# A change to a kernel

A Trainium2 kernel in Tile for eight cores. Each change is traced through the code before it is run; then its result is given, and at the end why.

## The inputs

From the reference program:

~~~python
D_MODEL = 1024
BATCH = 1
SEQ = 128
DEPTH = 2
DEC_BATCH = 1
DEC_SEQ = 256
PAST_LEN = 128
GRID_W = 64
N_EVEN = (DEPTH + 1) // 2
N_ODD = DEPTH // 2
D_CONV = D_MODEL // 2
CONV_W = 3
MLA_HEADS = 8
NOPE_DIM = 64
ROPE_DIM = 32
V_DIM = (D_MODEL // 2) // MLA_HEADS
QK_DIM = NOPE_DIM + ROPE_DIM
Q_RANK = 3 * D_MODEL // 8
KV_RANK = D_MODEL // 4
AX_FREQS = ROPE_DIM // 4
ROPE_BASE = 10000.0
Q_BLOCK = 128
EV_SPLITS = [D_CONV, 2 * D_CONV, 3 * D_CONV, 3 * D_CONV + Q_RANK, 3 * D_CONV + Q_RANK + KV_RANK]
EV_IN = 3 * D_CONV + Q_RANK + KV_RANK + ROPE_DIM
EV_MIX = D_CONV + MLA_HEADS * V_DIM
CHUNK = 128
D_GM = D_MODEL
GM_GROUPS = 8
GM_CH = D_GM // GM_GROUPS
N_EXPERTS = 16
N_GROUPS = 4
EXP_PER_GROUP = N_EXPERTS // N_GROUPS
TOP_K = 2
D_EXPERT = D_MODEL // 4
EPS = 1e-6
kernel_name = "hybrid_flow_prefix_conv_mla_gmlp_moe"
_drawn_inputs = setup_float32
def setup_float32(seed: int = 0) -> dict:
    key = jax.random.key(0)
    ks = iter(jax.random.split(key, 40))
    nrm = lambda shape, sc: jax.random.normal(next(ks), shape, jnp.float32) * sc
    D = D_MODEL
    return {
        "x_prompt": nrm((BATCH, SEQ, D), 1.0),
        "x_sample": nrm((DEC_BATCH, DEC_SEQ, D), 1.0),
        "cache_ckv": nrm((DEC_BATCH, N_EVEN, PAST_LEN, KV_RANK), 1.0),
        "cache_krope": nrm((DEC_BATCH, N_EVEN, PAST_LEN, ROPE_DIM), 1.0),
        "c": nrm((DEC_BATCH, D), 1.0),
        "c_ctx": nrm((D,), 1.0),
        "w_ada": nrm((DEPTH, D, 6 * D), 0.5 * D ** -0.5),
        "b_ada": nrm((DEPTH, 6 * D), 0.02),
        "g_mix": 1.0 + nrm((DEPTH, D), 0.02),
        "g_ffn": 1.0 + nrm((DEPTH, D), 0.02),
        "g_final": 1.0 + nrm((D,), 0.02),
        "ev_w_in": nrm((N_EVEN, D, EV_IN), D ** -0.5),
        "conv_w": nrm((N_EVEN, CONV_W, D_CONV), CONV_W ** -0.5),
        "q_norm_g": 1.0 + nrm((N_EVEN, Q_RANK), 0.02),
        "w_q_up": nrm((N_EVEN, Q_RANK, MLA_HEADS * QK_DIM), Q_RANK ** -0.5),
        "kv_norm_g": 1.0 + nrm((N_EVEN, KV_RANK), 0.02),
        "w_kv_up": nrm((N_EVEN, KV_RANK, MLA_HEADS * (NOPE_DIM + V_DIM)), KV_RANK ** -0.5),
        "ev_w_out": nrm((N_EVEN, EV_MIX, D), EV_MIX ** -0.5),
        "gm_w_in": nrm((N_ODD, D, 2 * D_GM), D ** -0.5),
        "gm_v_g": 1.0 + nrm((N_ODD, D_GM), 0.02),
        "gm_w_s": nrm((N_ODD, GM_GROUPS, CHUNK, CHUNK), CHUNK ** -0.5),
        "gm_b_s": 1.0 + nrm((N_ODD, GM_GROUPS, CHUNK), 0.02),
        "gm_w_out": nrm((N_ODD, D_GM, D), D_GM ** -0.5),
        "router_w": nrm((D, N_EXPERTS), D ** -0.5),
        "router_b": nrm((N_EXPERTS,), 0.01),
        "moe_w1": nrm((DEPTH, N_EXPERTS, D, D_EXPERT), D ** -0.5),
        "moe_w3": nrm((DEPTH, N_EXPERTS, D, D_EXPERT), D ** -0.5),
        "moe_w2": nrm((DEPTH, N_EXPERTS, D_EXPERT, D), D_EXPERT ** -0.5),
    }
def setup_float32(seed=0):
    import zlib
    import numpy as np
    out = dict(_drawn_inputs(seed))
    spreads = {}
    factors = {'cache_krope': 3.249,
     'g_final': 2.916,
     'q_norm_g': 8.0,
     'kv_norm_g': 3.053,
     'gm_v_g': 2.997,
     'gm_b_s': 3.735}
    for name, (base, spread) in spreads.items():
        noise = np.random.default_rng([zlib.crc32(name.encode()), seed]).standard_normal(out[name].shape)
        drawn = base * np.exp(spread * noise) if base else spread * noise
        out[name] = __import__('jax').numpy.asarray(drawn.astype(out[name].dtype))
    for name, factor in factors.items():
        out[name] = (out[name] * factor).astype(out[name].dtype)
    return out
def setup_inputs():
    return {k: jnp.asarray(v).astype(jnp.bfloat16) for k, v in setup_float32(0).items()}
~~~

## The kernel

This version passes the check below. Parts that the changes do not touch are left out, as marked.

~~~python
import numpy as np
from concourse import mybir
import concourse.bass as bass
BF = mybir.dt.bfloat16
F32 = mybir.dt.float32
HF = mybir.dt.float16
AF = mybir.ActivationFunctionType
OP = mybir.AluOpType
X = mybir.AxisListType.X
EPS = 1e-6
SC = 96.0 ** -0.5
C8 = ("core_a", "core_b", "hbm")
def input_shard_spec():
    return {
        "c": (None, C8),
        "c_ctx": (C8,),
        "w_ada": (None, C8, None),
        "conv_w": (None, None, C8),
        "w_kv_up": (None, None, C8),
        "gm_v_g": (None, C8),
        "gm_w_s": (None, C8, None, None),
        "gm_b_s": (None, C8, None),
# ... lines 23 to 41 left out
def kernel(tc, ins, outs):
    nc = tc.nc
    V, S, P, G, SP = nc.vector, nc.scalar, nc.tensor, nc.gpsimd, nc.sync
# ... lines 45 to 47 left out
    for a in range(4):
        for i in range(4):
            for j in range(4):
                tri[:, a * 16 + i * 4 + j] = 1.0 if j < i else 0.0
    tri_dram = nc.inline_tensor(tri, name="tri_table")
    eye_np = np.zeros((128, 192), np.float32)
# ... lines 54 to 69 left out
    def dep(inst, on):
        if on is not None:
            tc.add_manual_dep(
                inst.ins, on.ins.name,
                mybir.DependencyInfo(mybir.DependencyClass.Sync, mybir.DependencyReason.DATA),
                reason="order bulk load")
        return inst
    def after(inst, on):
        if on is not None:
            tc.add_manual_dep(
                inst.ins, on.ins.name,
                mybir.DependencyInfo(mybir.DependencyClass.NoSync, mybir.DependencyReason.DATA),
                reason="issue order")
        return inst
    def tables(name, on=None):
        return after(S.preload_act_table_set(name), on)
    with tc.sbuf_pool(name="sb", bufs=1) as sb, tc.sbuf_pool(name="wk", bufs=2) as wk, \
            tc.psum_pool(name="pa", bufs=4) as pa, tc.psum_pool(name="pb", bufs=2) as pb, \
            tc.psum_pool(name="pc", bufs=1) as pcp, \
            tc.manual_schedule(engines={
                mybir.EngineType.SP, mybir.EngineType.Pool, mybir.EngineType.PE,
                mybir.EngineType.DVE, mybir.EngineType.Activation}):
        def T(shape, dt, name, tag=None):
            return sb.tile(shape, dt, name=name, tag=tag or name)
        def PA(dt=F32, shape=(128, 384)):
            return pa.tile(list(shape), dt, tag="pa", name="pat")
        def PB(dt=F32, shape=(128, 384)):
            return pb.tile(list(shape), dt, tag="pb", name="pbt")
        cv = T([128, 2], BF, "cv")
        S.dma_start(out=cv[:, 1:2], in_=ins["c"][0].unsqueeze(1))
        G.dma_start(out=cv[:, 0:1], in_=ins["c_ctx"][:].unsqueeze(1))
        tables("natural_log_exp_and_others")
        eye = T([128, 192], F32, "eye")
        wada = [T([128, 6144], BF, "wada0", "wA"), None]
        for a, b in ((0, 768), (768, 2048)):
            SP.dma_start(out=wada[0][:, a:b], in_=ins["w_ada"][0, :, a:b])
        SP.dma_start(out=eye[:], in_=eye_dram[:])
        xo = T([48, 1024], BF, "xo")
        gid = G.partition_id()
        G.dma_start(out=xo[16:48, :], in_=ins["x_sample"][0, bass.ds(gid * 32, 32), :])
        G.dma_start(out=xo[0:16, :], in_=ins["x_prompt"][0, bass.ds(gid * 16, 16), :])
        ckc = T([128, 256], BF, "ckc")
        G.dma_start(out=ckc[:], in_=ins["cache_ckv"][0, 0])
        krc = T([128, 64], BF, "krc")
        G.dma_start(out=krc[:, 0:32], in_=ins["cache_krope"][0, 0])
        vrs = {}
        vrow = {}
        def vload(q, nm, ap, n):
            vrs[nm] = T([n, 128], BF, "vr_" + nm)
            q.dma_start(out=vrs[nm][:], in_=ap)
        br = T([96, 128], BF, "br")
        SP.dma_start(out=br[:], in_=ins["b_ada"].rearrange("l (k p) -> (l k) p", p=128))
        vload(SP, "g_mix", ins["g_mix"].rearrange("l (k p) -> (l k) p", p=128), 16)
        wi = T([128, 8, 672], BF, "wi", "wB")
        def load_win(lo, n, hs_, on=None):
            for h in hs_:
                dep(SP.dma_start(out=wi[:, 4 * h:4 * h + 4, lo:lo + n],
                             in_=ins["ev_w_in"][0, 512 * h:512 * h + 512, 1536 + lo:1536 + lo + n].rearrange("(k p) m -> p k m", p=128)), on if h == hs_[0] else None)
        load_win(384, 288, (0,))
        pid = SP.partition_id()
        load_win(384, 288, (1,))
        ropeo = T([128, 48], F32, "ropeo")
        def rsqrt(out, ssq, n):
            S.activation(out=out, in_=ssq, func=AF.Ln, scale=1.0 / n, bias=epst[0:out.shape[0], :])
            return S.activation(out=out, in_=out, func=AF.Exp, scale=-0.5)
        pay = [32, 64, 96]
        ada_s = [T([128, n], F32, "ada_s%d" % i) for i, n in enumerate(pay)]
        ada_r = [T([128, 8, n], F32, "ada_r%d" % i) for i, n in enumerate(pay)]
        md = [T([128, 48, 2], F32, "md%d" % l) for l in range(2)]
        kvs = T([128, 6, 48], HF, "kvs")
        kvr = T([128, 8, 6, 48], HF, "kvr")
        qs = T([128, 8, 48], F32, "qs")
        qr = T([128, 8, 48], F32, "qr")
        mix = [T([128, 8, 48], HF, "mix%d" % l, "mix") for l in range(2)]
        mixr = [T([128, 8, 48], HF, "mixr%d" % l) for l in range(2)]
        hs = [[T([128, 4, 48], HF, "hs%d%d" % (i, h)) for h in range(2)] for i in range(4)]
        hall = [[T([128, 8, 4, 48], HF, "hall%d%d" % (i, h)) for h in range(2)] for i in range(4)]
        cs = [T([16, 48], HF, "cs%d" % l) for l in range(2)]
        crv = [T([16, 8, 48], HF, "crv%d" % l) for l in range(2)]
        ys = [[None] * 4 for l in range(2)]
        yr = [[T([128, 8, 2, 48], HF, "yr%d%d" % (l, i)) for i in range(4)] for l in range(2)]
        sq_s = T([128, 3], F32, "sq_s")
# ... lines 152 to 155 left out
        with tc.collective(replica_groups=groups, shared_outs=[t[:] for t in shared], sems=28) as cc:
# ... lines 157 to 168 left out
            def send(out, in_, **kw):
                s = sems.pop(0)
                n = cc.remote_dma_broadcast_einops(out, in_, remote_sem=s, **kw)
                cc.wait_inc(s, n, acquire=[out])
                return cc.last_trigger
            def send_h(i):
                return [send(hall[i][h][:], hs[i][h][:], repeat="R p k c -> S p R k c") for h in range(2)]
            def flat(t):
                return t[:].rearrange("p k c -> p (k c)")
            def r8(ps):
                return ps.rearrange("p (r c) -> p r c", r=8)
            def split(hi, lo, src):
                a = S.copy(out=hi, in_=src)
                return a, V.tensor_tensor(out=lo, in0=src, in1=hi, op=OP.subtract)
            SEG = ((1, slice(16, 48), 32), (0, slice(0, 16), 16))
            zs = T([128, 384], BF, "zs")
            V.memset(zs[:], 0.0)
            def busy(n):
                ps = PB()
                for _ in range(n):
                    P.matmul(ps[:], lhsT=zs[:, 0:128], rhs=zs[:], start=True, stop=True)
            ce = T([128, 2], F32, "ce")
            S.activation(out=ce[:], in_=cv[:], func=AF.Exp, scale=-1.0)
            V.tensor_scalar(out=ce[:], in0=ce[:], scalar1=1.0, scalar2=None, op0=OP.add)
            V.reciprocal(out=ce[:], in_=ce[:])
            c32 = T([128, 2], F32, "c32")
            V.tensor_tensor(out=c32[:], in0=ce[:], in1=cv[:], op=OP.mult)
            cT = T([128, 2, 2], HF, "cT")
            V.tensor_copy(out=cT[:, 0, :], in_=c32[:])
            V.tensor_tensor(out=cT[:, 1, :], in0=c32[:], in1=cT[:, 0, :], op=OP.subtract)
            ident = T([128, 128], BF, "ident")
            V.tensor_copy(out=ident[:], in_=eye[:, 0:128])
            V.tensor_copy(out=idh[:], in_=eye[:, 0:128])
            def ada(i, l, b0, nb):
                pm = PB()
                for m in range(nb):
                    P.matmul(pm[:, 4 * m:4 * m + 4], lhsT=wada[l][:, (b0 + m) * 128:(b0 + m + 1) * 128],
                             rhs=cT[:].rearrange("p a b -> p (a b)"), start=True, stop=True)
                ada.red = V.tensor_reduce(out=ada_s[i][:].rearrange("p (m v) -> p m v", v=2),
                                          in_=pm[:, 0:4 * nb].rearrange("p (m h v) -> p m v h", h=2, v=2), axis=X, op=OP.add)
                return send(ada_r[i][:], ada_s[i][:], repeat="R p f -> S p R f")
            def ada_sum(i, l, b0, nb):
                m = md[l][:, b0:b0 + nb, :]
                V.tensor_reduce(out=m.rearrange("p m v -> p (m v)"), in_=ada_r[i][:].rearrange("p r f -> p f r"), axis=X, op=OP.add)
                V.tensor_tensor(out=m, in0=m, in1=bt[:, l * 48 + b0:l * 48 + b0 + nb].unsqueeze(2).broadcast_to([128, nb, 2]), op=OP.add)
            tr_a0 = ada(0, 0, 0, 16)
            xown = [T([128, 4, 48], F32, "xown%d" % h, "xA%d" % h) for h in range(2)]
            pxo = []
            for h in range(2):
                ps = PA()
                for k in range(4):
                    P.matmul(ps[:, k * 48:(k + 1) * 48], lhsT=xo[:, (4 * h + k) * 128:(4 * h + k + 1) * 128], rhs=ident[0:48, 0:48],
                             start=True, stop=True)
                pxo.append(ps)
            wkv = T([128, 2, 128], BF, "wkv")
            G.dma_start(out=wkv[:], in_=ins["w_kv_up"][0].rearrange("(k p) m -> p k m", p=128))
            vload(G, "kvg", ins["kv_norm_g"].rearrange("l (k p) -> (l k) p", p=128), 2)
            vload(G, "qg", ins["q_norm_g"].rearrange("l (k p) -> (l k) p", p=128), 3)
            cw = T([3, 64], BF, "cw")
            G.dma_start(out=cw[:], in_=ins["conv_w"][0])
            kr3 = krc[:].rearrange("p (o a h f) -> p o a h f", o=2, a=2, h=2)
            G.tensor_copy(out=kr3[:, 1, :, 0, :], in_=kr3[:, 0, :, 1, :])
            G.tensor_scalar(out=kr3[:, 1, :, 1, :], in0=kr3[:, 0, :, 0, :], scalar1=-1.0, scalar2=None, op0=OP.mult)
            def rstd_begin():
                return pcp.tile([128, 48], F32, tag="pc0", name="pss_")
            def sq_act(x, n):
                sq = wk.tile([128, 4, 48], HF, name="sqo")
                S.activation(out=sq[:, 0:n], in_=x, func=AF.Square)
                return sq
            def sq_mm(ps, sq, n0, n, total=8, tok=False):
                for k in range(n):
                    if tok:
                        P.matmul(ps[0:48, 0:1], lhsT=sq[:, k, :], rhs=ones[:, 0:1], start=(n0 + k == 0), stop=(n0 + k == total - 1))
                        continue
                    P.matmul(ps[:], lhsT=ones[:], rhs=sq[:, k, :], start=(n0 + k == 0), stop=(n0 + k == total - 1))
            def rstd_end(ps, n=1024):
                r = wk.tile([128, 48], F32, name="rso")
                rsqrt(r[:], ps[:], n)
                return r
            def tokbc(r, n=8):
                return r[:].unsqueeze(1).broadcast_to([128, n, 48])
            def k4c(ps, n=4):
                return ps.rearrange("p (k c) -> p k c", k=n)
            sqx = [sq_act(k4c(pxo[0][:, 0:192]), 4)]
            xb = wk.tile([128, 4, 48], HF, name="sqo")
            V.tensor_copy(out=flat(xb), in_=pxo[1][:, 0:192])
            V.tensor_tensor(out=xb[:], in0=xb[:], in1=xb[:], op=OP.mult)
            sqx.append(xb)
            psx = rstd_begin()
            for h in range(2):
                sq_mm(psx, sqx[h], 4 * h, 4)
            rx = rstd_end(psx)
            dep(SP.dma_start(out=ropeo[:], in_=rope_dram[bass.ds(pid, 1)].rearrange("o p c -> (o p) c")), ada.red)
            load_win(0, 384, (0, 1))
            wqr = T([128, 3, 768], BF, "wqr", "hid")
            for k in range(3):
                SP.dma_start(out=wqr[:, k], in_=ins["w_q_up"][0, k * 128:(k + 1) * 128, :])
            vt = T([128, 48], F32, "vt")
            bt = T([128, 96], F32, "bt")
            cwt = T([64, 3], F32, "cwt")
            def vmake(nms):
                c0 = vmake.n
                ps = PB()
                for nm in nms:
                    n = vrs[nm].shape[0]
                    vrow[nm] = (vmake.n, vmake.n + n)
                    P.matmul(ps[:, vmake.n:vmake.n + n], lhsT=vrs[nm][:], rhs=ident[0:n, 0:n], start=True, stop=True)
                    vmake.n += n
                V.tensor_copy(out=vt[:, c0:vmake.n], in_=ps[:, c0:vmake.n])
            vmake.n = 0
            def vec(nm, l=0, n=8):
                a, _ = vrow[nm]
                return vt[:, a + l * n:a + (l + 1) * n]
            pvr = PB()
            P.matmul(pvr[:, 128:224], lhsT=br[:], rhs=ident[0:96, 0:96], start=True, stop=True)
            V.tensor_copy(out=bt[:], in_=pvr[:, 128:224])
            vmake(["g_mix"])
            busy(9)
            def gains(l, kind, g, name):
                A = T([128, 8, 2], F32, name)
                V.scalar_tensor_tensor(out=A[:], in0=md[l][:, kind * 8:kind * 8 + 8, :], scalar=1.0,
                                       in1=vec(g, l).unsqueeze(2).broadcast_to([128, 8, 2]), op0=OP.add, op1=OP.mult)
                return A
            def widen(src, name):
                w = T([128, 8, 48], F32, name, name[:2])
                G.tensor_copy(out=w[:, :, 0:16], in_=src[:, :, 0:1].broadcast_to([128, 8, 16]))
                G.tensor_copy(out=w[:, :, 16:48], in_=src[:, :, 1:2].broadcast_to([128, 8, 32]))
                return w
            def mod(l, kind):
                return md[l][:, kind * 8:(kind + 1) * 8, :]
            xr = [T([128, 4, 48], F32, "xr%d" % h, "xa%d" % h) for h in range(2)]
            for h in range(2):
                V.tensor_tensor(out=xr[h][:], in0=k4c(pxo[h][:, 0:192]), in1=tokbc(rx, 4), op=OP.mult)
            ada_sum(0, 0, 0, 16)
            A0 = gains(0, 1, "g_mix", "A0m")
            h0 = [T([128, 4, 48], F32, "h0%d" % h, "h32%d" % h) for h in range(2)]
            h0l = [T([128, 4, 48], HF, "h0l%d" % h) for h in range(2)]
            for o in range(2):
                for j, sl, n in SEG:
                    for h in range(2):
                        kb = slice(4 * h, 4 * h + 4)
                        (V if j else G).tensor_tensor(
                            out=h0[h][:, :, sl], in0=(h0 if o else xr)[h][:, :, sl],
                            in1=(mod(0, 0) if o else A0[:])[:, kb, j:j + 1].broadcast_to([128, 4, n]), op=OP.add if o else OP.mult)
            for h in range(2):
                S.copy(out=hs[0][h][:], in_=h0[h][:])
            for h in range(2):
                hs_c = V.tensor_tensor(out=h0l[h][:], in0=h0[h][:], in1=hs[0][h][:], op=OP.subtract)
            send(hall[0][0][:], hs[0][0][:], repeat="R p k c -> S p R k c")
            for h in range(2):
                S.copy(out=flat(xown[h]), in_=pxo[h][:, 0:192])
            wr = T([128, 8, 64], BF, "wr")
            V.tensor_copy(out=wr[:].rearrange("p k (o f) -> p k o f", o=2), in_=wi[:, :, 640:672].unsqueeze(2).broadcast_to([128, 8, 2, 32]))
            def bulk(dst, src, on=None):
                dep(SP.dma_start(out=dst, in_=src), on)
            def proj2(ps, w, lo, n):
                for j, t in enumerate((hs[0], h0l)):
                    for k in range(8):
                        P.matmul(ps, lhsT=w[:, k, lo:lo + n], rhs=t[k // 4][:, k % 4, :], start=(j == 0 and k == 0), stop=(j == 1 and k == 7))
            pkv = PA()
            for m in range(2):
                proj2(pkv[:, m * 48:(m + 1) * 48], wi, 384 + m * 128, 128)
            sqk = sq_act(k4c(pkv[:, 0:96], 2), 2)
            pkr = PA()
            proj2(pkr[64:128, 0:48], wr, 0, 64)
            vmake(["kvg", "qg"])
            pskv = rstd_begin()
            sq_mm(pskv, sqk, 0, 2, 2)
            rkv = rstd_end(pskv, 256)
            pq = PA()
            for m in range(3):
                proj2(pq[:, m * 48:(m + 1) * 48], wi, m * 128, 128)
            wq = T([128, 24, 128], BF, "wq", "w13_1")
            wc = T([128, 8, 3, 64], BF, "wc", "wgu")
            def load_wc(i, on):
                bulk(wc[:, :, i, :], ins["ev_w_in"][0, :, bass.ds(pid * 64 + i * 512, 64)].rearrange("(k p) m -> p k m", p=128), on)
            load_wc(1, None)
            V.tensor_tensor(out=kv32[64:128, 2, :], in0=pkr[64:128, 0:48], in1=ropeo[64:128, :], op=OP.mult)
            kvg = vec("kvg", 0, 2)
            for j in range(2):
                V.scalar_tensor_tensor(out=kv32[:, j, :], in0=pkv[:, j * 48:(j + 1) * 48], scalar=kvg[:, j:j + 1], in1=rkv[:],
                                       op0=OP.mult, op1=OP.mult)
            S.copy(out=kvs[:, 0:3, :], in_=kv32[:])
            q32 = T([128, 3, 48], F32, "q32")
            V.tensor_tensor(out=q32[:], in0=k4c(pq[:, 0:144], 3),
                            in1=vec("qg", 0, 3).unsqueeze(2).broadcast_to([128, 3, 48]), op=OP.mult)
            kv_i = V.tensor_tensor(out=kvs[:, 3:6, :], in0=kv32[:], in1=kvs[:, 0:3, :], op=OP.subtract)
            tr_kv = send(kvr[:], kvs[:], repeat="R p f c -> S p R f c")
            send(hall[0][1][:], hs[0][1][:], repeat="R p k c -> S p R k c")
            qhl = T([128, 2, 3, 48], HF, "qhl")
            split(qhl[:, 0], qhl[:, 1], q32[:])
            sqq = sq_act(k4c(pq[:, 0:144], 3), 3)
            kT = T([128, 2, 512], HF, "kT")
            vv = T([128, 4, 64], HF, "vv")
            ckT = T([128, 2, 128], HF, "ckT")
            pck = PB()
            for k in range(2):
                P.matmul(pck[:, k * 128:(k + 1) * 128], lhsT=ckc[:, k * 128:(k + 1) * 128], rhs=ident[:], start=True, stop=True)
            S.copy(out=ckT[:].rearrange("p k c -> p (k c)"), in_=pck[:, 0:256])
            pck2 = pcp.tile([128, 384], F32, tag="pc1", name="pck2")
            P.matmul(pck2[64:128, 0:128], lhsT=krc[:], rhs=ident[:], start=True, stop=True)
            for k in range(2):
                P.matmul(pck2[0:64, 0:128], lhsT=wkv[:, k, 0:64], rhs=ckT[:, k, :], start=(k == 0), stop=(k == 1))
            S.copy(out=kT[:, 0, 384:512], in_=pck2[:, 0:128])
            for k in range(2):
                P.matmul(pck2[:, 128:192], lhsT=ckT[:, k, :], rhs=wkv[:, k, 64:128], start=(k == 0), stop=(k == 1))
            P.matmul(pck2[0:64, 192:195], lhsT=cw[:], rhs=ident[0:3, 0:3], start=True, stop=True)
            S.copy(out=vv[:, 3, :], in_=pck2[:, 128:192])
            for k in range(3):
                src = wqr[:, k].rearrange("p (h m) -> p h m", h=8)
                dst = wq[:, 8 * k:8 * k + 8]
                V.tensor_copy(out=dst[:, :, 0:96], in_=src)
                V.tensor_copy(out=dst[:, :, 96:128], in_=src[:, :, 64:96])
            V.tensor_tensor(out=kT[:, 1, 384:512], in0=pck2[:, 0:128], in1=kT[:, 0, 384:512], op=OP.subtract)
            V.tensor_copy(out=cwt[:], in_=pck2[0:64, 192:195])
            busy(3)
            pqu = PA()
            for h in range(8):
                for j in range(2):
                    for k in range(3):
                        P.matmul(pqu[:, h * 48:(h + 1) * 48], lhsT=wq[:, k * 8 + h, :], rhs=qhl[:, j, k, :],
                                 start=(j == 0 and k == 0), stop=(j == 1 and k == 2))
                if h == 1:
                    psq = rstd_begin()
                    sq_mm(psq, sqq, 0, 3, 3)
            rq = rstd_end(psq, 384)
            tq = T([128, 48], F32, "tq")
            V.tensor_tensor(out=tq[:], in0=rq[:], in1=ropeo[:], op=OP.mult)
            qf_i = V.tensor_tensor(out=qs[:], in0=pqu[:].rearrange("p (h c) -> p h c", h=8), in1=tokbc(tq), op=OP.mult)
            tr_q = send(qr[:], qs[:], rearrange="R p S h -> S p R h")
            load_wc(2, qf_i)
            load_wc(0, None)
            wo = [T([128, 8, 1024], BF, "wo0", "wo"), None]
            for i in range(4):
                bulk(wada[0][:, 2048 + 1024 * i:3072 + 1024 * i], ins["w_ada"][0, :, 2048 + 1024 * i:3072 + 1024 * i],
                     None)
            first = None
            for h in range(4):
                cols = slice(h * 256, (h + 1) * 256)
                for p in range(2):
                    bulk(wo[0][64 * p:64 * p + 64, :, cols],
                         ins["ev_w_out"][0, 512 * p:512 * p + 512, cols].rearrange("(k p) m -> p k m", p=64), first)
                    first = None
            for q, nm, ap, n in ((G, "g_ffn", ins["g_ffn"].rearrange("l (k p) -> (l k) p", p=128), 16),
                                 (G, "g_fin", ins["g_final"].rearrange("(k p) -> k p", p=128), 8),
                                 (G, "vg", ins["gm_v_g"][:, :], 1)):
                vload(q, nm, ap, n)
            rw = T([128, 8, 16], BF, "rw")
            G.dma_start(out=rw[:], in_=ins["router_w"].rearrange("(k p) e -> p k e", p=128))
            rb = T([48, 16], BF, "rb")
            G.dma_start(out=rb[:], in_=ins["router_b"][:].partition_broadcast(48))
            trit = T([48, 64], F32, "trit")
            G.dma_start(out=trit[:], in_=tri_dram[:])
            eself = T([16, 2, 128], F32, "eself", "bt_")
            G.dma_start(out=eself[:], in_=esel_dram[bass.ds(gid, 1)].rearrange("o e (a m) -> (o e) a m", a=2))
            w2 = [None] * 2
            w13t = [[None] * 2 for _ in range(2)]
            def load_moe13(l, e, on):
                t = T([128, 2, 8, 256], BF, "w13_%d%d" % (l, e), "w13_%d" % e)
                w13t[l][e] = t
                for h in range(2):
                    rows = slice(512 * h, 512 * h + 512)
                    for j, nm in ((0, "moe_w1"), (1, "moe_w3")):
                        bulk(t[:, j, 4 * h:4 * h + 4], ins[nm][l, e, rows].rearrange("(k p) f -> p k f", p=128), on)
                        on = None
            def load_moe2(l, on):
                w2[l] = T([128, 2, 2, 1024], BF, "w2_%d" % l, "wB")
                for e in range(2):
                    for h in range(2):
                        bulk(w2[l][:, e, h], ins["moe_w2"][l, e, h * 128:(h + 1) * 128, :], on)
                        on = None
            wcf = wc[:].rearrange("p k i c -> p k (i c)")
            def projc(i):
                ps = PA()
                for k in range(8):
                    P.matmul(r8(ps[0:64, :]), lhsT=wcf[:, k, i * 64:(i + 1) * 64], rhs=hall[0][k // 4][:, :, k % 4, :],
                             start=(k == 0), stop=(k == 7))
                return ps
            pk = PA()
            n = 0
            for j in range(2):
                for k in range(2):
                    P.matmul(r8(pk[0:64, :]), lhsT=wkv[:, k, 0:64], rhs=kvr[:, :, 3 * j + k, :], start=(n == 0), stop=(n == 3))
                    n += 1
            for j in range(2):
                P.matmul(r8(pk[64:128, :]), lhsT=sel[64:128, :], rhs=kvr[64:128, :, 3 * j + 2, :], start=(j == 0), stop=(j == 1))
            pvT = PB()
            n = 0
            for j in range(2):
                for k in range(2):
                    P.matmul(r8(pvT[0:64, :]), lhsT=wkv[:, k, 64:128], rhs=kvr[:, :, 3 * j + k, :], start=(n == 0), stop=(n == 3))
                    n += 1
            pcg = projc(1)
            cg = T([64, 384], F32, "cg", "sgt")
            qT = T([128, 2, 384], HF, "qT")
            qseg = ((slice(128, 384), slice(16, 48)), (slice(0, 128), slice(0, 16)))
            split(kT[:, 0, 0:384], kT[:, 1, 0:384], pk[:])
            for o, c in qseg:
                S.copy(out=r8(qT[:, 0, o]), in_=qr[:, :, c])
                V.tensor_tensor(out=r8(qT[:, 1, o]), in0=qr[:, :, c], in1=r8(qT[:, 0, o]), op=OP.subtract)
            vT = T([64, 384], HF, "vT")
            S.copy(out=r8(vT[:, 0:128]), in_=r8(pvT[0:64, :])[:, :, 0:16])
            S.copy(out=r8(vT[:, 128:384]), in_=r8(pvT[0:64, :])[:, :, 16:48])
            S.copy(out=cg[:], in_=pcg[0:64, :])
            po = pcp.tile([128, 384], F32, tag="pc1", name="po")
            psc = {}
            tiles = (1, 2, 0)
            nks = {0: 128, 1: 384, 2: 384}
            def score(t, pairs, n):
                pss = psc[t]
                for a, b in pairs:
                    ql = qT[:, a, t * 128:(t + 1) * 128]
                    kk = r8(kT[:, b, 0:384])
                    if t == 0:
                        P.matmul(r8(pss[:, 0:128]), lhsT=ql, rhs=kk[:, :, 0:16], start=(n == 0), stop=(n == 2))
                    else:
                        P.matmul(r8(pss[:, 0:256]), lhsT=ql, rhs=kk[:, :, 16:48], start=(n == 0), stop=(n == 2))
                    n += 1
            for t in tiles:
                psc[t] = PA()
            for t in (1, 2):
                for n, (a, b) in enumerate(((0, 0), (1, 0), (0, 1))):
                    P.matmul(psc[t][:, 256:384], lhsT=qT[:, a, t * 128:(t + 1) * 128], rhs=kT[:, b, 384:512],
                             start=(n == 0), stop=(n == 2))
                score(t, ((0, 0), (1, 0), (0, 1)), 0)
            score(0, ((0, 0), (1, 0), (0, 1)), 0)
            st = {}
            def sm_a(t):
                nk = nks[t]
                mx = wk.tile([128, 1], F32, name="mx")
                V.tensor_reduce(out=mx[:], in_=psc[t][:, 0:nk], axis=X, op=OP.max)
                nm = wk.tile([128, 1], F32, name="nm")
                V.tensor_scalar(out=nm[:], in0=mx[:], scalar1=-SC, scalar2=None, op0=OP.mult)
                pe = T([128, 384], HF, "pe%d" % t)
                sm = wk.tile([128, 1], F32, name="sm")
                S.activation(out=pe[:, 0:nk], in_=psc[t][:, 0:nk], func=AF.Exp, bias=nm[:], scale=SC, accum_out=sm[:])
                st[t] = [pe, sm]
            def sm_b(t):
                nk = nks[t]
                pe, sm = st[t]
                ri = wk.tile([128, 1], F32, name="ri")
                V.reciprocal(out=ri[:], in_=sm[:])
                V.tensor_scalar(out=pe[:, 0:nk], in0=pe[:, 0:nk], scalar1=ri[:], scalar2=None, op0=OP.mult)
                ppt = PB(HF, (128, 384))
                for j in range(nk // 128):
                    P.transpose(ppt[:, j * 128:(j + 1) * 128], pe[:, j * 128:(j + 1) * 128], idh[:])
                pT = T([128, 384], HF, "pT%d" % t)
                S.copy(out=pT[:, 0:nk], in_=ppt[:, 0:nk])
                st[t].append(pT)
            def sm_c(t):
                vt0 = 0 if t == 0 else 1
                nk = nks[t]
                for j in range(nk // 128):
                    P.matmul(po[64:128, t * 128:(t + 1) * 128], lhsT=vv[:, vt0 + j, :], rhs=st[t][2][:, j * 128:(j + 1) * 128],
                             start=(j == 0), stop=(j == nk // 128 - 1))
            pvi = projc(2)
            sm_a(1)
            sm_a(2)
            sm_a(0)
            pvv = PB(HF, (128, 3, 64))
            for t in range(3):
                P.transpose(pvv[:, t, :], vT[:, t * 128:(t + 1) * 128], idh[0:64, 0:64])
            sm_b(1)
            S.copy(out=vv[:, 0:3, :], in_=pvv[:])
            sm_b(2)
            pb_ = projc(0)
            for sl, o, m in ((slice(0, 16), 1, 128), (slice(16, 48), 131, 256)):
                V.tensor_tensor(out=r8(cvp[:, o:o + m]), in0=r8(pvi[0:64, :])[:, :, sl], in1=r8(cg[:])[:, :, sl], op=OP.mult)
            cy = T([64, 386], F32, "cy", "ug")
            S.activation(out=cy[:], in_=cvp[:, 0:386], func=AF.Copy, scale=cwt[:, 0:1])
            sm_b(0)
            sm_c(1)
            sm_c(2)
            sm_c(0)
            V.scalar_tensor_tensor(out=cy[:], in0=cvp[:, 1:387], scalar=cwt[:, 1:2], in1=cy[:], op0=OP.mult, op1=OP.add)
            V.scalar_tensor_tensor(out=cy[:], in0=cvp[:, 2:388], scalar=cwt[:, 2:3], in1=cy[:], op0=OP.mult, op1=OP.add)
            for sl, o, m in ((slice(0, 16), 0, 128), (slice(16, 48), 130, 256)):
                V.tensor_tensor(out=mix[0][0:64, :, sl], in0=r8(pb_[0:64, :])[:, :, sl], in1=r8(cy[:, o:o + m]), op=OP.mult)
            for sl, o, m in ((slice(16, 48), 128, 256), (slice(0, 16), 0, 128)):
                S.copy(out=mix[0][64:128, :, sl], in_=r8(po[64:128, o:o + m]))
            tr_m0 = send(mixr[0][:], mix[0][:], rearrange="R p S f -> S p R f")
            load_moe13(0, 0, tr_m0)
            ada(1, 0, 16, 32)
            busy(8)
            ada_sum(1, 0, 16, 32)
            vmake(["g_ffn", "g_fin", "vg"])
            g2 = widen(mod(0, 2), "g2_0")
            Af = widen(gains(0, 4, "g_ffn", "A0f"), "Af0")
# ... lines 557 to 601 left out
            def router(l, h32):
                pr = PB()
                for k in range(8):
                    P.matmul(pr[0:48, 0:16], lhsT=h32[k // 4][:, k % 4, :], rhs=rwf[:, k, :], start=(k == 0), stop=(k == 7))
                sg = wk.tile([48, 16], F32, name="sg")
# ... lines 607 to 610 left out
                se = wk.tile([48, 16], F32, name="se")
                V.tensor_tensor(out=se[:], in0=sg[:], in1=rbf[:], op=OP.add)
                s4 = se[:].rearrange("p (g e) -> p g e", e=4)
                pm = wk.tile([48, 4, 2], F32, name="pm")
                s22 = se[:].rearrange("p (g a b) -> p g a b", a=2, b=2)
                V.tensor_tensor(out=pm[:], in0=s22[:, :, :, 0], in1=s22[:, :, :, 1], op=OP.max)
                pa_ = wk.tile([48, 4, 2], F32, name="pa_")
                V.tensor_tensor(out=pa_[:], in0=s22[:, :, :, 0], in1=s22[:, :, :, 1], op=OP.add)
                t1 = wk.tile([48, 4], F32, name="t1")
                V.tensor_tensor(out=t1[:], in0=pm[:, :, 0], in1=pm[:, :, 1], op=OP.add)
                t2 = wk.tile([48, 4], F32, name="t2")
                V.tensor_reduce(out=t2[:], in_=pa_[:], axis=X, op=OP.max)
                gs = wk.tile([48, 4], F32, name="gs")
                V.tensor_tensor(out=gs[:], in0=t1[:], in1=t2[:], op=OP.max)
                def beaten(v, n, name):
# ... lines 626 to 628 left out
                    a = wk.tile(shp, F32, name="bt_a" + name)
                    b = wk.tile(shp, F32, name="bt_b" + name)
# ... lines 631 to 635 left out
                    r = wk.tile([48, n, 4], F32, name="bt_r" + name)
# ... lines 637 to 640 left out
                gm = wk.tile([48, 4], F32, name="gm")
                V.tensor_scalar(out=gm[:], in0=gr[:, 0, :], scalar1=0.5, scalar2=None, op0=OP.is_lt)
                w = wk.tile([48, 4, 4], F32, name="wsel")
# ... lines 644 to 646 left out
                den = wk.tile([48, 1], F32, name="den")
                V.tensor_reduce(out=den[:], in_=w[:].rearrange("p g e -> p (g e)"), axis=X, op=OP.add)
                V.reciprocal(out=den[:], in_=den[:])
                cw_ = wk.tile([48, 16], HF, name="cw_")
# ... lines 651 to 653 left out
            def moe(l, h32, last, post):
# ... lines 655 to 658 left out
                def flush():
                    for f, sa in pend:
                        V.tensor_tensor(out=hid[:, f, :], in0=sa[:], in1=pcb[f // 2][:], op=OP.mult)
                    del pend[:]
                pcb = []
                for f in range(4):
# ... lines 665 to 670 left out
                    for n, (ps, j, k) in enumerate(order):
                        P.matmul(r8(ps[:]), lhsT=wt[:, j, k, fs], rhs=ha[k // 4][:, :, k % 4, :], start=(k == 0), stop=(k == 7))
                        if f == 1 and n == 7:
                            pct = PB(HF, (16, 48))
                            P.transpose(pct[:], cw_[:], idh[0:48, 0:48])
                            V.tensor_copy(out=cs[l][:], in_=pct[:])
# ... lines 677 to 681 left out
                    if f == 2:
                        for e in range(2):
                            pe_ = pcp.tile([128, 384], F32, tag="pc%d" % e, name="pcb")
                            P.matmul(pe_[:], lhsT=esel[:, e, :], rhs=crv[l][:].rearrange("e r c -> e (r c)"), start=True, stop=True)
                            pcb.append(pe_)
                    if f >= 2:
# ... lines 688 to 690 left out
                def w2mm(d, js):
                    if d not in pd:
                        pd[d] = PA()
                    for j in js:
                        P.matmul(pd[d][:], lhsT=w2[l][:, j // 2, j % 2, d * 128:(d + 1) * 128], rhs=hid[:, j, :],
                                 start=(j == 0), stop=(j == 3))
# ... lines 697 to 699 left out
                for d in range(8):
                    q, o = d // 2, d % 2
                    if o == 0:
                        ys[l][q] = T([128, 8, 2, 48], HF, "ys%d%d" % (l, q), "ys%d" % q)
                    w2mm(d, (3,) if d < 3 else range(4))
                    yd, pr = ys[l][q][:, :, o, :], r8(pd[d][:])
                    if d < 7:
                        (V.tensor_copy if o else S.copy)(out=yd, in_=pr)
                    else:
                        S.copy(out=yd[:, 0:4], in_=pr[:, 0:4])
                        V.tensor_copy(out=yd[:, 4:8], in_=pr[:, 4:8])
                    if o == 1:
# ... lines 712 to 714 left out
            def moe_sum(l, xprev, gate, name, tok=False):
# ... lines 716 to 718 left out
                for i in range(4):
                    h, q = i // 2, i % 2
                    ps = PB()
                    for r in range(8):
                        P.matmul(ps[:, 0:96], lhsT=idh[:], rhs=yr[l][i][:, r].rearrange("p d c -> p (d c)"),
# ... lines 724 to 733 left out
            busy(8)
            h32, tr_h1 = modulated(x1, ps1, Af, Bf, 1, True)
            load_moe13(0, 1, tr_h1[1])
            esel = T([16, 2, 128], HF, "esel")
# ... lines 738 to 748 left out
            def loads1():
                wada[1] = T([128, 6144], BF, "wada1", "wA")
                for i in range(6):
                    bulk(wada[1][:, i * 1024:(i + 1) * 1024], ins["w_ada"][1, :, i * 1024:(i + 1) * 1024])
                load_moe2(0, None)
                SP.dma_start(out=wgv[:], in_=ins["gm_w_in"][0, :, bass.ds(pid * 128 + 1024, 128)].rearrange("(k p) m -> p k m", p=128))
                SP.dma_start(out=wgu[:], in_=ins["gm_w_in"][0, :, bass.ds(pid * 128, 128)].rearrange("(k p) m -> p k m", p=128))
                SP.dma_start(out=wsl[:], in_=ins["gm_w_s"][0, 0])
                SP.dma_start(out=bsb[:], in_=ins["gm_b_s"][0, 0].partition_broadcast(128))
                wo[1] = T([128, 8, 1024], BF, "wo1", "wo")
                for h in range(8):
                    bulk(wo[1][:, h], ins["gm_w_out"][0, h * 128:(h + 1) * 128, :])
            def post0():
                ada_sum(2, 1, 0, 48)
                m1["A1m"] = gains(1, 1, "g_mix", "A1m")
                m1["A1f"] = gains(1, 4, "g_ffn", "A1f")
                m1["Am"] = widen(m1["A1m"], "Am1")
                m1["Bm"] = widen(mod(1, 0), "Bm1")
# ... lines 767 to 775 left out
            h1 = hall[2]
            pst = PB(HF, (128, 384))
            for k in range(2):
                P.transpose(pst[:, k * 128:(k + 1) * 128], sk[:, k, :], idh[:])
            P.transpose(pst[:, 256:288], sk[64:96, 2, :], idh[64:96, 64:96])
            sto = T([128, 288], BF, "sto")
            S.copy(out=sto[:], in_=pst[:, 0:288])
            SP.dma_start(out=outs[2][0, 0], in_=sto[:, 0:256])
            SP.dma_start(out=outs[3][0, 0], in_=sto[:, 256:288])
            pws = PB(BF, (128, 128))
            P.transpose(pws[:], wsl[:], ident[:])
            S.copy(out=wsT[:], in_=pws[:])
            busy(10)
            pvt, put = PA(), PA()
            def mmg(ps, w, ks):
                for k in ks:
                    P.matmul(r8(ps[:]), lhsT=w[:, k, :], rhs=h1[k // 4][:, :, k % 4, :], start=(k == 0), stop=(k == 7))
# ... lines 793 to 801 left out
            V.tensor_tensor(out=vsq[:], in0=vgT[:], in1=vgT[:], op=OP.mult)
            pq1 = PB()
            for t in range(3):
                P.matmul(pq1[:, t:t + 1], lhsT=vsq[:, t * 128:(t + 1) * 128], rhs=ones[:, 0:1], start=True, stop=True)
            sq_i = V.tensor_copy(out=sq_s[:], in_=pq1[:, 0:3])
            send(sq_r[:], sq_s[:], repeat="R p f -> S p R f")
# ... lines 808 to 810 left out
            tables("natural_log_exp_and_others")
            pvn = PB(HF, (128, 384))
            for t in range(3):
                P.transpose(pvn[:, t * 128:(t + 1) * 128], vgT[:, t * 128:(t + 1) * 128], idh[:])
# ... lines 815 to 820 left out
            for t in (1, 2, 0):
                V.tensor_scalar(out=vn[:, t, :], in0=pvn[:, t * 128:(t + 1) * 128], scalar1=vr2[:, t:t + 1], scalar2=None, op0=OP.mult)
                P.matmul(psp[:, t * 128:(t + 1) * 128], lhsT=vn[:, t, :], rhs=wsT[:], start=True, stop=True)
            sgt = T([128, 3, 128], F32, "sgt")
            V.scalar_tensor_tensor(out=sgt[:], in0=psp[:].rearrange("p (t c) -> p t c", t=3), scalar=vec("vg", 0, 1),
# ... lines 826 to 833 left out
            busy(8)
            h32b, tr_h3 = modulated(x3, ps3, m1["Af"], m1["Bf"], 3, True)
            load_moe2(1, tr_h3[1])
            moe(1, h32b, lambda: None, lambda: None)
            x4, ps4 = moe_sum(1, x3, m1["g5"], "x4", True)
            yf = []
            for h in range(2):
# ... lines 841 to 845 left out
            for h in range(2):
                pf = PB(BF, (48, 512))
                for k in range(4):
                    P.transpose(pf[:, k * 128:(k + 1) * 128], yf[h][:, k, :], ident[:])
                if h:
                    V.tensor_scalar(out=fin_s[h][:], in0=pf[:], scalar1=r[:], scalar2=None, op0=OP.mult)
                else:
                    S.activation(out=fin_s[h][:], in_=pf[:], func=AF.Copy, scale=r[:])
                send(fin_r[h][:], fin_s[h][:], repeat="R p f -> S p R f")
# ... lines 855 to 859 left out
~~~

## The check

Each version is built for the chip and then run in the instruction-level simulator with its race detector on. The run must end, and the outputs must be finite and agree with the reference within bounds. A version can fail by a data race, a semaphore race, a deadlock, NaN or inf, wrong values, a read of memory that it has not written, or a refusal by the build. The simulator fills memory that was never written with NaN and refuses most reads of bytes that still belong to an earlier tile. Tile gives a tile its slot at its first write; tiles of one tag take their slots in the order in which the code first writes them, while other ready work may be reordered; a deadlock over slots is found when the kernel is built.

## Change 1, to the kernel above

~~~diff
--- before.py
+++ after.py
@@ -108,10 +108,6 @@
         gid = G.partition_id()
         G.dma_start(out=xo[16:48, :], in_=ins["x_sample"][0, bass.ds(gid * 32, 32), :])
         G.dma_start(out=xo[0:16, :], in_=ins["x_prompt"][0, bass.ds(gid * 16, 16), :])
-        ckc = T([128, 256], BF, "ckc")
-        G.dma_start(out=ckc[:], in_=ins["cache_ckv"][0, 0])
-        krc = T([128, 64], BF, "krc")
-        G.dma_start(out=krc[:, 0:32], in_=ins["cache_krope"][0, 0])
         vrs = {}
         vrow = {}
         def vload(q, nm, ap, n):
@@ -226,9 +222,10 @@
             vload(G, "qg", ins["q_norm_g"].rearrange("l (k p) -> (l k) p", p=128), 3)
             cw = T([3, 64], BF, "cw")
             G.dma_start(out=cw[:], in_=ins["conv_w"][0])
-            kr3 = krc[:].rearrange("p (o a h f) -> p o a h f", o=2, a=2, h=2)
-            G.tensor_copy(out=kr3[:, 1, :, 0, :], in_=kr3[:, 0, :, 1, :])
-            G.tensor_scalar(out=kr3[:, 1, :, 1, :], in0=kr3[:, 0, :, 0, :], scalar1=-1.0, scalar2=None, op0=OP.mult)
+            ckc = T([128, 256], BF, "ckc")
+            G.dma_start(out=ckc[:], in_=ins["cache_ckv"][0, 0])
+            krc = T([128, 64], BF, "krc")
+            G.dma_start(out=krc[:, 0:32], in_=ins["cache_krope"][0, 0])
             def rstd_begin():
                 return pcp.tile([128, 48], F32, tag="pc0", name="pss_")
             def sq_act(x, n):
@@ -331,18 +328,32 @@
             sqk = sq_act(k4c(pkv[:, 0:96], 2), 2)
             pkr = PA()
             proj2(pkr[64:128, 0:48], wr, 0, 64)
-            vmake(["kvg", "qg"])
             pskv = rstd_begin()
             sq_mm(pskv, sqk, 0, 2, 2)
             rkv = rstd_end(pskv, 256)
             pq = PA()
             for m in range(3):
                 proj2(pq[:, m * 48:(m + 1) * 48], wi, m * 128, 128)
+            kT = T([128, 2, 512], HF, "kT")
+            vv = T([128, 4, 64], HF, "vv")
+            ckT = T([128, 2, 128], HF, "ckT")
+            pck = PB()
+            for k in range(2):
+                P.matmul(pck[:, k * 128:(k + 1) * 128], lhsT=ckc[:, k * 128:(k + 1) * 128], rhs=ident[:], start=True, stop=True)
             wq = T([128, 24, 128], BF, "wq", "w13_1")
+            def wq_prep(k):
+                src = wqr[:, k].rearrange("p (h m) -> p h m", h=8)
+                dst = wq[:, 8 * k:8 * k + 8]
+                V.tensor_copy(out=dst[:, :, 0:96], in_=src)
+                V.tensor_copy(out=dst[:, :, 96:128], in_=src[:, :, 64:96])
             wc = T([128, 8, 3, 64], BF, "wc", "wgu")
             def load_wc(i, on):
                 bulk(wc[:, :, i, :], ins["ev_w_in"][0, :, bass.ds(pid * 64 + i * 512, 64)].rearrange("(k p) m -> p k m", p=128), on)
-            load_wc(1, None)
+            for i in (1, 2, 0):
+                load_wc(i, None)
+            wq_prep(0)
+            wq_prep(1)
+            vmake(["kvg", "qg"])
             V.tensor_tensor(out=kv32[64:128, 2, :], in0=pkr[64:128, 0:48], in1=ropeo[64:128, :], op=OP.mult)
             kvg = vec("kvg", 0, 2)
             for j in range(2):
@@ -358,29 +369,11 @@
             qhl = T([128, 2, 3, 48], HF, "qhl")
             split(qhl[:, 0], qhl[:, 1], q32[:])
             sqq = sq_act(k4c(pq[:, 0:144], 3), 3)
-            kT = T([128, 2, 512], HF, "kT")
-            vv = T([128, 4, 64], HF, "vv")
-            ckT = T([128, 2, 128], HF, "ckT")
-            pck = PB()
-            for k in range(2):
-                P.matmul(pck[:, k * 128:(k + 1) * 128], lhsT=ckc[:, k * 128:(k + 1) * 128], rhs=ident[:], start=True, stop=True)
             S.copy(out=ckT[:].rearrange("p k c -> p (k c)"), in_=pck[:, 0:256])
-            pck2 = pcp.tile([128, 384], F32, tag="pc1", name="pck2")
-            P.matmul(pck2[64:128, 0:128], lhsT=krc[:], rhs=ident[:], start=True, stop=True)
-            for k in range(2):
-                P.matmul(pck2[0:64, 0:128], lhsT=wkv[:, k, 0:64], rhs=ckT[:, k, :], start=(k == 0), stop=(k == 1))
-            S.copy(out=kT[:, 0, 384:512], in_=pck2[:, 0:128])
-            for k in range(2):
-                P.matmul(pck2[:, 128:192], lhsT=ckT[:, k, :], rhs=wkv[:, k, 64:128], start=(k == 0), stop=(k == 1))
-            P.matmul(pck2[0:64, 192:195], lhsT=cw[:], rhs=ident[0:3, 0:3], start=True, stop=True)
-            S.copy(out=vv[:, 3, :], in_=pck2[:, 128:192])
-            for k in range(3):
-                src = wqr[:, k].rearrange("p (h m) -> p h m", h=8)
-                dst = wq[:, 8 * k:8 * k + 8]
-                V.tensor_copy(out=dst[:, :, 0:96], in_=src)
-                V.tensor_copy(out=dst[:, :, 96:128], in_=src[:, :, 64:96])
-            V.tensor_tensor(out=kT[:, 1, 384:512], in0=pck2[:, 0:128], in1=kT[:, 0, 384:512], op=OP.subtract)
-            V.tensor_copy(out=cwt[:], in_=pck2[0:64, 192:195])
+            wq_prep(2)
+            kr3 = krc[:].rearrange("p (o a h f) -> p o a h f", o=2, a=2, h=2)
+            G.tensor_copy(out=kr3[:, 1, :, 0, :], in_=kr3[:, 0, :, 1, :])
+            G.tensor_scalar(out=kr3[:, 1, :, 1, :], in0=kr3[:, 0, :, 0, :], scalar1=-1.0, scalar2=None, op0=OP.mult)
             busy(3)
             pqu = PA()
             for h in range(8):
@@ -391,17 +384,26 @@
                 if h == 1:
                     psq = rstd_begin()
                     sq_mm(psq, sqq, 0, 3, 3)
+            pck2 = pcp.tile([128, 384], F32, tag="pc1", name="pck2")
+            P.matmul(pck2[64:128, 0:128], lhsT=krc[:], rhs=ident[:], start=True, stop=True)
+            for k in range(2):
+                P.matmul(pck2[0:64, 0:128], lhsT=wkv[:, k, 0:64], rhs=ckT[:, k, :], start=(k == 0), stop=(k == 1))
+            for k in range(2):
+                P.matmul(pck2[:, 128:192], lhsT=ckT[:, k, :], rhs=wkv[:, k, 64:128], start=(k == 0), stop=(k == 1))
+            P.matmul(pck2[0:64, 192:195], lhsT=cw[:], rhs=ident[0:3, 0:3], start=True, stop=True)
             rq = rstd_end(psq, 384)
+            S.copy(out=kT[:, 0, 384:512], in_=pck2[:, 0:128])
+            S.copy(out=vv[:, 3, :], in_=pck2[:, 128:192])
             tq = T([128, 48], F32, "tq")
             V.tensor_tensor(out=tq[:], in0=rq[:], in1=ropeo[:], op=OP.mult)
             qf_i = V.tensor_tensor(out=qs[:], in0=pqu[:].rearrange("p (h c) -> p h c", h=8), in1=tokbc(tq), op=OP.mult)
+            V.tensor_tensor(out=kT[:, 1, 384:512], in0=pck2[:, 0:128], in1=kT[:, 0, 384:512], op=OP.subtract)
+            V.tensor_copy(out=cwt[:], in_=pck2[0:64, 192:195])
             tr_q = send(qr[:], qs[:], rearrange="R p S h -> S p R h")
-            load_wc(2, qf_i)
-            load_wc(0, None)
             wo = [T([128, 8, 1024], BF, "wo0", "wo"), None]
             for i in range(4):
                 bulk(wada[0][:, 2048 + 1024 * i:3072 + 1024 * i], ins["w_ada"][0, :, 2048 + 1024 * i:3072 + 1024 * i],
-                     None)
+                     kv_i if i == 0 else qf_i if i == 2 else None)
             first = None
             for h in range(4):
                 cols = slice(h * 256, (h + 1) * 256)
~~~

### Trace

1. The hunks, in order.
 - Hunk 1 removes the early `ckc` and `krc` tiles and their two Pool-queue loads.
 - Hunk 2 puts those loads after the `cw` load, and takes the two `kr3` Pool ops away from there.
 - Hunk 3 moves `vmake(["kvg", "qg"])` down. It moves `kT`, `vv`, `ckT`, `pck` (tag "pb") and its two matmuls up behind `pq`. It defines `wq_prep`, issues all three `load_wc` with no dependency, and runs `wq_prep(0)` and `wq_prep(1)` before `vmake`.
 - Hunk 4 leaves the `ckT` copy, then `wq_prep(2)` and the `kr3` ops. The `pck2` block (tag "pc1") leaves this place.
 - Hunk 5 puts the `pck2` matmuls after `pqu`, its two ACT copies after `rq`, and its two DVE reads after `qf_i`. The `wada[0]` loads now depend on `kv_i` (i = 0) and `qf_i` (i = 2).

2. Hunks 1 and 2: are `ckc` and `krc` written before every printed read? `ckc` is first read by `lhsT=ckc[:, k * 128:(k + 1) * 128]`, traced after its load. `krc[:, 0:32]` is loaded in hunk 2. Columns 32 to 63 come from the `kr3` ops: `kr3[:, 1, :, 0, :]` gives 32–39 and 48–55, and `kr3[:, 1, :, 1, :]` gives 40–47 and 56–63. That is all 32 columns. The full read `lhsT=krc[:]` is traced after both ops, so it takes a tracked read-after-write on the load and on both.

3. The `kr3` ops now stand on Pool behind the sends `tr_kv` and `hall[0][1]`. Pool instructions do not bar one another between Q7 cores, as the GPSIMD page warns. Here each op reads and writes the same partition, so no core reads another core's output. The second op reads only columns 0–31, which the first does not write. Their neighbour `tr_q` uses `qr` and `qs`, not `krc`.

4. Can Pool be stuck before `kr3`, should the sends be triggered there? The queue of the trigger is not printed. `tr_kv` needs `kvs`, made by ACT `S.copy(out=kvs[:, 0:3, :], ...)` and DVE `kv_i`. Neither reads `krc` or `pck2`. PE reads `krc` only after `pqu`, so the chain runs kv_i, send, kr3, pck2, without a return edge.

5. Hunk 3, PSUM slots of tag "pb", two bufs. In writing order: `pvr` slot 0, `vmake(["g_mix"])` slot 1, `busy(9)` slot 0, `pck` slot 1, `vmake(["kvg","qg"])` slot 0, then `busy(3)` on whichever of the two is freed first, up to the starting parity. `pck` reuses the slot of the g_mix `vmake`, freed by its DVE copy into `vt`. `busy(9)` has no reader, so its slot frees when its matmuls end.
 `busy(3)` needs one of the two slots freed: that of `vmake(["kvg","qg"])` by its DVE copy into `vt`, or that of `pck` by `S.copy(out=ckT...)`. Can that copy wait on PE work behind `busy(3)`? ACT before it runs `rkv`, the `kvs` copy, the `split` copy and `sqq`. `rkv` needs `sq_mm(pskv, ...)`; `kvs` needs `kv32`, hence `vt`, hence the `vmake` matmuls; `split` and `sqq` need `pq`. All those matmuls precede `busy(3)` on PE, so the slot frees.

6. The DVE order: `wq_prep(0)`, `wq_prep(1)`, `vmake` copy, `kv32`, `q32`, `kv_i`, `split`, `wq_prep(2)`. The first two wait for `wqr`, loaded on SP before, in `for k in range(3): SP.dma_start(out=wqr[:, k], ...)`. SP ahead of that waits at `ropeo` for `ada.red`, a DVE op far earlier. No loop arises.

7. Does `pqu` see all of `wq`? It reads `wq[:, k * 8 + h, :]` for k 0 to 2 and h 0 to 7, so 24 blocks. `wq_prep(k)` writes blocks 8k to 8k+7: 0–7, 8–15, 16–23. Columns 0–95 and 96–127 cover each block. All three calls are traced before the first `pqu` matmul. `wq` is the first printed holder of "w13_1"; the later `load_moe13(0, 1, ...)` comes after its last read.

8. `vec("kvg", 0, 2)` and `vec("qg", 0, 3)` need `vrow` entries. `vmake` is still called above both, and still after g_mix, so `vmake.n` gives 16–17 and 18–20 as before. `vrs` for both names is filled by Pool loads much earlier.

9. Tag "pa", four bufs: `pxo[0]`, `pxo[1]`, `pkv`, `pkr`, then `pq` on the slot of `pxo[0]` and `pqu` on that of `pxo[1]`. Their last readers, the `xown` copies, precede on ACT. The order is not altered by the diff; `pck` belongs to "pb".

10. `wc`: three loads fill `wc[:, :, i, :]` for i = 1, 2, 0, disjoint. `wc` is the first printed holder of "wgu", so dropping the `qf_i` dependency leaves no earlier reader to overwrite. `projc` reads it later and takes tracked edges. The new loop variable `i` is not read by a printed closure; `send_h` and `ada` take theirs as arguments.

11. Hunk 5, `pck2` bits. The groups in order: [64:128, 0:128] one matmul; [0:64, 0:128] two; [:, 128:192] two; [0:64, 192:195] one. The third group's start clears the written bits of all four quadrants in that bank, but the PSUM page says that only bits go, not data. Groups one and two are finished by then; nothing accumulates onto them again. The fourth clears quadrants 0 and 1 after group three is complete. All of columns 0–191 hold data for the copies.

12. Could ACT and DVE hit the `pck2` bank together, or meet PE there? All PE writes come first, then `kT[:, 0, 384:512]` and `vv[:, 3, :]` on ACT, then the DVE subtract and the `cwt` copy. Tile orders accesses of two engines in one bank of a tile, so these serialise. `psq` lies in "pc0", another bank. `po`, next in "pc1", waits for the DVE `cwt` read, which has no need of `po`.

13. `rq` now comes on ACT just before the two copies; it needs `psq`. `qf_i` on DVE needs `rq`, `pqu`, `ropeo`. The subtract follows and reads `kT[:, 0, 384:512]`, written by the ACT copy traced above. `kT`, `vv`, `cwt` are first consumed in the scores, `sm_c` and `cy`, all later.

14. New SP waits: `kv_i if i == 0 else qf_i if i == 2 else None`. Both names are bound above. SP then holds until `qf_i`. What `qf_i` needs from SP (`wqr`, `wi` and `ropeo` among others) was issued earlier, and `tr_q` is traced before these loads. The columns 2048 to 6143 are read first by `ada(1, 0, 16, 32)`, after them. No cycle.

15. Operands are the same instructions on the same engines: Pool touches SBUF `krc` only, DVE takes one PSUM input in the subtract. Semaphore order of the sends stays kvr, hall01, qr. The left-out bodies of `modulated`, `moe` and others are not touched. No fault was found. The riskiest new access is `pck` held across `vmake` with two "pb" slots; `S.copy(out=ckT[:]...)`, ahead of `busy(3)` and dependent on earlier PE work only, closes it. The forecast is a pass.

Verdict before the run: it passes the check (chance of passing: 92 in 100).

### Result

The version passed the check.

## Why change 1 passed

A near version read memory that it had not written, or went out of bounds:

~~~text
concourse.bass_interp.WorkerFailure: Worker process crashed during simulation: 1 (exit code 1), 2 (exit code 1), 3 (exit code 1), 4 (exit code 1), 5 (exit code 1), 6 (exit code 1), 7 (exit code 1), 8 (exit code 1)
Worker 1 raised RuntimeError: Attempt to read data for sbuf tensor krc_255 (id: 82) accessed memory that's partially uninitialized
(The other workers' errors are in this exception's `raised`, and on stderr.)
~~~

From that version to this one:

~~~diff
--- before.py
+++ after.py
@@ -372,4 +372,7 @@
             S.copy(out=ckT[:].rearrange("p k c -> p (k c)"), in_=pck[:, 0:256])
             wq_prep(2)
+            kr3 = krc[:].rearrange("p (o a h f) -> p o a h f", o=2, a=2, h=2)
+            G.tensor_copy(out=kr3[:, 1, :, 0, :], in_=kr3[:, 0, :, 1, :])
+            G.tensor_scalar(out=kr3[:, 1, :, 1, :], in0=kr3[:, 0, :, 0, :], scalar1=-1.0, scalar2=None, op0=OP.mult)
             busy(3)
             pqu = PA()
@@ -394,7 +397,4 @@
             tq = T([128, 48], F32, "tq")
             V.tensor_tensor(out=tq[:], in0=rq[:], in1=ropeo[:], op=OP.mult)
-            kr3 = krc[:].rearrange("p (o a h f) -> p o a h f", o=2, a=2, h=2)
-            G.tensor_copy(out=kr3[:, 1, :, 0, :], in_=kr3[:, 0, :, 1, :])
-            G.tensor_scalar(out=kr3[:, 1, :, 1, :], in0=kr3[:, 0, :, 0, :], scalar1=-1.0, scalar2=None, op0=OP.mult)
             qf_i = V.tensor_tensor(out=qs[:], in0=pqu[:].rearrange("p (h c) -> p h c", h=8), in1=tokbc(tq), op=OP.mult)
             V.tensor_tensor(out=kT[:, 1, 384:512], in0=pck2[:, 0:128], in1=kT[:, 0, 384:512], op=OP.subtract)
~~~

`lhsT=krc[:]` reads all 64 columns. The load fills only `krc[:, 0:32]`; the two `kr3` Pool ops write 32–39 with 48–55, and 40–47 with 56–63. Hunk 2 of the change takes those ops away from their early place, so the easiest break is to put them back behind the reader. Here they stand after `wq_prep(2)`, ahead of `busy(3)`, `pqu` and `P.matmul(pck2[64:128, 0:128], lhsT=krc[:], ...)`. Tile derives the read-after-write edges from the traced access history, so the matmul waits for the load and for both ops.

The near version differs only in that place: the ops came after `tq`, and so after the `pck2` matmuls. Nothing traced earlier had written columns 32–63, and the later writes could give the matmul no producer edge. The message says `krc_255` was "partially uninitialized". It does not name the reader, but of the printed readers of `krc` only that matmul touches unwritten columns, since the `kr3` ops read only the loaded columns 0–31. The rule that unwritten bytes may as a rule not be read comes from the message; the order comes from the code.

Holding `pck` across `vmake` also closes: `S.copy(out=ckT...)` and the ACT work before it need, of PE, only matmuls ahead of `busy(3)`. No chip run is shown.

The trace in hindsight. The forecast was right. Step 2 decided it: it recounted the columns the load and both `kr3` ops fill, and found `lhsT=krc[:]` "traced after both ops". That is exactly the order the near version broke. Step 15 ranked `pck` as the riskiest access, although the near run shows `krc` to be the sharper one; step 2 had already closed it.

Step 4 rested on an unprinted trigger queue and said so; the pass shows no deadlock there in the simulator. It also settles, for the simulator, the "pb" slots of step 5, the SP waits on `kv_i` and `qf_i` in step 14, and the `pck2` bank order of steps 11 and 12.

To carry over. When a change moves a block that fills part of a tile, list which columns each writer fills and check that every writer is traced before the first read of the whole tile.
